# A change to a kernel

A Trainium2 kernel in raw Bass. Each change is traced through the code before it is run; then its result is given, and at the end why.

## The inputs

From the reference program:

~~~python
D_MODEL = 1024
BATCH = 1
SEQ = 2048
DEPTH = 2
RET_HEADS = 4
RET_QK_DIM = 64
RET_V_DIM = 128
RET_CHUNK = 128
MLA_HEADS = 4
MLA_Q_RANK = 384
MLA_KV_RANK = 256
MLA_NOPE_DIM = 128
MLA_ROPE_DIM = 64
MLA_V_DIM = 128
ATTN_BLOCK = 128
ROPE_DIM = 64
ROPE_BASE = 10000.0
CONV_WIDTH = D_MODEL
CONV_KERNEL = 31
EPS = 1e-6
RET_WIDTH = RET_HEADS * RET_V_DIM
MLA_WIDTH = MLA_HEADS * MLA_V_DIM
MIX_WIDTH = RET_WIDTH + MLA_WIDTH
EV_SPLITS = (RET_HEADS * RET_QK_DIM, RET_HEADS * RET_QK_DIM, RET_WIDTH, RET_WIDTH,
             MLA_Q_RANK, MLA_KV_RANK, MLA_ROPE_DIM, MLA_WIDTH)
EV_IN_WIDTH = 2 * RET_HEADS * RET_QK_DIM + 2 * RET_WIDTH + MLA_Q_RANK + MLA_KV_RANK + MLA_ROPE_DIM + MLA_WIDTH
OD_IN_WIDTH = 3 * CONV_WIDTH
N_EVEN = (DEPTH + 1) // 2
N_ODD = DEPTH // 2
kernel_name = 'hybrid_retention_mla_conformer_encoder'
~~~

The reference program's inputs, by name, type and shape:

~~~text
x: float32 [1, 2048, 1024]
c: float32 [1, 1024]
positions: int32 [1, 2048]
ada_w: float32 [2, 1024, 3072]
ada_b: float32 [2, 3072]
pre_g: float32 [2, 1024]
post_g: float32 [2, 1024]
ev_w_in: float32 [1, 1024, 2752]
ev_dec_f: float32 [1, 4]
ev_dec_b: float32 [1, 4]
ev_q_norm_g: float32 [1, 384]
ev_w_uq: float32 [1, 384, 768]
ev_kv_norm_g: float32 [1, 256]
ev_w_ukv: float32 [1, 256, 1024]
ev_w_out: float32 [1, 1024, 1024]
od_w_in: float32 [1, 1024, 3072]
od_b_in: float32 [1, 3072]
od_dw_w: float32 [1, 31, 1024]
od_dw_b: float32 [1, 1024]
od_ln_g: float32 [1, 1024]
od_ln_b: float32 [1, 1024]
od_w_out: float32 [1, 1024, 1024]
~~~

## The kernel

This version passes the check below. Parts that the changes do not touch are left out, as marked.

~~~python
import math
from contextlib import ExitStack
import concourse.bass as bass
from concourse import mybir
F32 = mybir.dt.float32
F32R = mybir.dt.float32r
I32 = mybir.dt.int32
ALU = mybir.AluOpType
ACT = mybir.ActivationFunctionType
AX = mybir.AxisListType
P = 128
D = 1024
S = 2048
NT = S // P
KD = D // P
EPS = 1e-6
H = 4
DK, DV = 64, 128
QR, KVR = 384, 256
NOPE, ROPE = 128, 64
HALF = ROPE // 2
TAPS = 31
PAD = TAPS // 2
RET_COLS = 2 * H * DK + 2 * H * DV
MLA_COLS = QR + KVR + ROPE + H * DV
SCALE = float(NOPE + ROPE) ** -0.5
BANK = 512
C_ID, C_ONE, C_FWD, C_BWD, C_IDX, C_FREQ = 0, P, 2 * P, 3 * P, 4 * P, 4 * P + 4
C_END = C_FREQ + HALF
K_C, K_ADAB, K_PRE, K_LNG, K_LNB = 0, KD, 7 * KD, 9 * KD, 10 * KD
K_ODD, O_DWB, O_BIN, O_END = 11 * KD, TAPS, TAPS + 1, TAPS + 4
K_QG = K_ODD + KD * O_END
K_KVG = K_QG + QR // P
# ... lines 34 to 37 left out
RP_END = 2560
# ... lines 39 to 48 left out
    def take(self, name, shape, dt=F32):
# ... lines 50 to 65 left out
    def sem(name):
        taken.append(nc.alloc_semaphore(name=name))
        return taken[-1]
    ctx.callback(end)
    return sem
def open_store(nc, ctx, early):
    st = Store()
    def sb(name, shape, dt=F32):
        return ctx.enter_context(nc.sbuf_tensor(name, shape, dt))
    def sb_early(name, shape, dt=F32):
        return early.enter_context(nc.sbuf_tensor(name, shape, dt))
    st.const = sb("const", [P, C_FWD])
    st.cols = sb("cols", [P, K_END])
    st.silu_c = sb("silu_c", [P, KD])
    st.gain = sb("gain", [P, 2, KD])
    st.shift = sb("shift", [P, 2, KD])
    st.gate = [sb("gate0", [P, D])]
    st.q_w = sb("q_w", [P, H, 2])
    st.k_w = sb("k_w", [P, H, 2])
    st.c_w = sb("c_w", [P, 2, H])
    st.held = ctx.enter_context(nc.semaphore("held"))
    st.neg_half = sb("neg_half", [P, 8])
    st.tail = sb("tail", [P, 8])
    st.cos = sb_early("cos", [P, NT, HALF])
    st.sin = sb_early("sin", [P, NT, HALF])
    st.table = sb_early("table", [P, C_END - C_FWD])
    st.decay = sb_early("decay", [P, H, P])
    def dram(name, shape, dt=F32):
        name = 'scratch_' + name
        return nc.dram_tensor(name, shape, dt, kind="Internal").ap()
    st.h_t = dram("h_t", [NT, P, D])
    st.ret_pack = dram("ret_pack", [NT, P, RP_END])
    st.mix = dram("mix", [S, D])
    st.q_t = dram("q_t", [H, P, S])
    st.k_t = dram("k_t", [H, P, S])
    st.qr_t = dram("qr_t", [H, ROPE, S])
    st.v = dram("v", [S, H * DV])
    st.mla_gate = dram("mla_gate", [S, H * DV])
    st.x1 = dram("x1", [S, D])
# ... lines 105 to 111 stand in the diff
        sem = counters(nc, ctx)
        NW = 5
        dec_row = sb("dec_row", [1, 2 * H])
        pos_i = sb("pos_i", [P, NT], I32)
        pos = sb("pos", [P, NT])
        ang, turns_i, turns, red, bit = turning
        low = sb("low", [P, 2 * H])
        mods = sb("mods", [P, 2 * KD])
        logit = sb("logit", [P, 2 * H])
        lg = sb("lg", [P, 2 * H])
        tiny = sb("tiny", [P, 8, 2 * H])
        expo = sb("expo", [P, H, P])
        expw = sb("expw", [P, 2 * H])
# ... lines 125 to 142 stand in the diff
        bit_ready = sem("bit_ready")
        red_step = sem("red_step")
        dec_done = sem("dec_done")
        v_step = sem("v_step")
        e_ready = sem("e_ready")
        a_step = sem("a_step")
        sq_done = sem("sq_done")
# ... lines 150 to 152 left out
        ident = st.const[:, C_ID:C_ID + P]
        ones = st.const[:, C_ONE:C_ONE + P]
        w_view = w.rearrange("(k a p) n -> k p a n", p=P, a=2)
        ada_view = ada_w.rearrange("(k p) n -> k p n", p=P)
        block = ctx.enter_context(nc.Block())
        @block.sync
        def _(sp):
            sp.dma_start(st.cols[:], cols).then_inc(small_in, 16)
            sp.dma_start(st.const[:], const[:, 0:C_FWD]).then_inc(small_in, 16)
# ... lines 162 to 174 stand in the diff
            sp.wait_ge(x_ahead[1], 16)
        @block.scalar
        def _(act):
            act.wait_ge(small_in, 80)
            act.activation(st.silu_c[:], st.cols[:, K_C:K_C + KD], ACT.Silu).then_inc(c_ready, 1)
            act.wait_ge(v_step, 3)
            act.activation(tiny[:, 1, :], tiny[:, 0, :], ACT.Exp, scale=-1.0).then_inc(a_step, 1)
            act.wait_ge(x_ahead[0], 16)
            act.activation(sq, xt[:, 0, :], ACT.Square, accum_out=ssq[:]).then_inc(sq_done, 1)
            act.wait_ge(rstd_done, 1)
            act.activation(xn[:], xt[:, 0, :], ACT.Copy, scale=rstd[:]).then_inc(xn_done, 1)
            act.wait_ge(e_ready, 1)
            act.activation(st.decay[:], expo[:], ACT.Exp)
# ... lines 188 to 201 stand in the diff
            pool.wait_ge(sq_done, 1)
            pool.tensor_scalar(ms[:], ssq[:], 1.0 / D, EPS, ALU.mult, ALU.add).then_inc(ms_done, 1)
            pool.wait_ge(ms_done, 2)
            pool.tensor_tensor(rstd[:], ms[:], st.neg_half[:, 0:1], ALU.pow).then_inc(rstd_done, 1)
            pool.wait_ge(pos_ready, 1)
            freq = st.table[:, C_FREQ - C_FWD:C_FREQ - C_FWD + HALF]
            pool.tensor_tensor(ang[:], pos[:].unsqueeze(2).broadcast_to([P, NT, HALF]),
                               freq.unsqueeze(1).broadcast_to([P, NT, HALF]), ALU.mult).then_inc(ang_ready, 1)
            angf = ang[:].rearrange("p t f -> p (t f)")
            pool.wait_ge(ang_ready, 1)
            pool.wait_ge(turn_ready, 1)
            pool.tensor_scalar(bit[:], turns[:], -6.28125, None, ALU.mult).then_inc(bit_ready, 1)
            pool.wait_ge(bit_ready, 1)
            for a in range(2):
                pool.tensor_tensor(red[:, a, :], bit[:, a, :], angf, ALU.add).then_inc(red_step, 1)
            for i, c in enumerate((-0.0019350051879882812, -3.0199159819e-07)):
                pool.wait_ge(red_step, 2 + i)
                pool.tensor_scalar(bit[:], turns[:], c, None, ALU.mult).then_inc(bit_ready, 1)
                pool.wait_ge(bit_ready, 2 + i)
                pool.tensor_tensor(red[:], red[:], bit[:], ALU.add).then_inc(red_step, 1)
            pool.wait_ge(red_step, 4)
            pool.tensor_scalar(red[:, 0, :], red[:, 0, :], 3.1415925, -3.1415925, ALU.min, ALU.max)
# ... lines 224 to 229 stand in the diff
            pe.matmul(dec_ps[:, 0:2 * H], ones[0:1, :], dec_row[:],
                      start=True, stop=True).then_inc(dec_done, 1)
# ... lines 232 to 242 stand in the diff
                return st.table[:, c - C_FWD:c - C_FWD + n]
            n = [0]
            def step(ins):
                n[0] += 1
                ins.then_inc(v_step, 1)
                dve.wait_ge(v_step, n[0])
            dve.wait_ge(small_in, 80)
            dve.wait_ge(c_ready, 1)
            def logs():
# ... lines 252 to 256 left out
                dve.wait_ge(a_step, 1)
# ... lines 258 to 267 left out
                step(dve.tensor_tensor(lg[:], low[:], u, ALU.subtract))
# ... lines 269 to 279 left out
            def folds():
                dve.wait_ge(a_step, 2)
                dve.tensor_scalar(st.decay[:], st.decay[:], float(DK) ** -0.5, None, ALU.mult)
                dve.tensor_scalar(st.k_w[:], st.k_w[:], float(DK) ** -0.5, None, ALU.mult)
            dve.tensor_copy(pos[:], pos_i[:]).then_inc(pos_ready, 1)
            logs()
            dve.wait_ge(ang_ready, 1)
            angf = ang[:].rearrange("p t f -> p (t f)")
            dve.tensor_scalar(turns_i[:, 0, :], angf, 0.15915494309189535, None, ALU.mult)
# ... lines 289 to 311 stand in the diff
            step(dve.tensor_tensor(scale1[:], mods[:, KD:2 * KD], st.cols[:, b0 + KD:b0 + 2 * KD], ALU.add))
            dve.scalar_tensor_tensor(st.gain[:, layer, :], scale1[:], 1.0,
                                     st.cols[:, K_PRE + layer * KD:K_PRE + (layer + 1) * KD], ALU.add, ALU.mult)
def project_retention(nc, st, x, xt, xn, ps_h, w_hi, w_lo, w_raw, w_in, h_hi, h_lo, pack, ahead, ada_w):
    with ExitStack() as ctx:
        def sb(name, shape, dt=F32):
            return ctx.enter_context(nc.sbuf_tensor(name, shape, dt))
        sem = counters(nc, ctx)
# ... lines 320 to 322 left out
        ht = sb("ht", [P, 2, KD, P])
        rc = sb("rc", [P, 2 * H, 2, HALF])
        rs = sb("rs", [P, 2 * H, 2, HALF])
        qk = sb("qk", [P, 2 * H, 2, HALF])
# ... lines 327 to 330 left out
        def bank(name):
            return ctx.enter_context(nc.psum_tensor(name, [P, BANK], F32))
        ps_h0, ps_h1 = ps_h
        ps_qk, ps_v, ps_g, ps_qf, ps_t, ps_kv = [
# ... lines 335 to 344 left out
        ht_ready = sem("ht_ready")
        hi_ready = sem("hi_ready")
        lo_ready = sem("lo_ready")
        h_stored = [sem(f"h_stored{i}") for i in range(2)]
        qk_done = sem("qk_done")
# ... lines 350 to 359 left out
        t_out = sem("t_out")
        st_out = sem("st_out")
        back_done = sem("back_done")
# ... lines 363 to 369 stand in the diff
        block = ctx.enter_context(nc.Block())
        @block.sync
        def _(sp):
            def load(t, s):
# ... lines 374 to 379 stand in the diff
                hold(sp, st, g_out, t + 1)
                hold(sp, st, t_out, 2 * t + 2)
                hold(sp, st, st_out, 2 * t + 2)
                sp.dma_start(st.ret_pack[NT - 1 - t], pack[s][:]).then_inc(pack_stored[s], 16)
# ... lines 384 to 392 left out
            for dst, src in ahead:
                sp.dma_start(dst, src).then_inc(ahead_in, 16)
# ... lines 395 to 405 left out
        def _(act):
            def norm(t, s, pair):
                if not (isinstance(t, int) and t < 2):
                    act.wait_ge(x_in[s], 16 * pair)
                act.activation(xn[:], xt[:, s, :], ACT.Square, accum_out=ssq[:, s:s + 1]).then_inc(ss_ready, 1)
                act.wait_ge(rstd_ready, t + 1)
                act.wait_ge(h_turned, t)
                act.activation(xn[:], xt[:, s, :], ACT.Copy, scale=rstd[:, s:s + 1]).then_inc(xn_ready, 1)
            def turn_out(t, s, pair):
                act.wait_ge(h_turned, t + 1)
                act.wait_ge(h_stored[s], 16 * pair)
                act.wait_ge(lo_ready, t)
                for k in range(KD):
                    src = (ps_h0, ps_h1)[k // 4]
                    ins = act.activation(ht[:, s, k, :], src[:, (k % 4) * P:(k % 4 + 1) * P], ACT.Identity,
                                         scale=st.gain[:, 0, k:k + 1], bias=st.shift[:, 0, k:k + 1])
                ins.then_inc(ht_ready, 1)
                act.wait_ge(ht_ready, t + 1)
                if not (isinstance(t, int) and t < 2):
                    act.wait_ge(g_done, t - 1)
                act.activation(h_hi[s][:], ht[:, s], ACT.Copy).then_inc(hi_ready, 1)
            def v_outs(t, s, pair):
                act.wait_ge(v_done, t + 1)
                act.wait_ge(pack_stored[s], 16 * pair)
                act.activation(pack[s][:, RP_V:RP_V + BANK], ps_v[:], ACT.Copy).then_inc(v_out, 1)
            def outs(t, s, pair):
                act.wait_ge(g_done, t + 1)
                act.activation(pack[s][:, RP_G:RP_G + BANK], ps_g[:], ACT.Silu).then_inc(g_out, 1)
                act.wait_ge(t_done, t + 1)
                act.activation(pack[s][:, RP_QF:RP_QF + BANK], ps_qf[:], ACT.Copy).then_inc(t_out, 1)
                act.activation(pack[s][:, RP_Q:RP_Q + BANK], ps_t[:], ACT.Copy).then_inc(t_out, 1)
            act.sem_inc(ss_ready, 1)
            act.sem_inc(xn_ready, 1)
            def split_w(j):
                act.wait_ge(w_in[j], 64)
# ... lines 441 to 447 stand in the diff
            def step(t, s, pair):
                turn_out(t + 1, 1 - s, pair + s)
                v_outs(t, s, pair)
# ... lines 451 to 457 left out
            turn_out(NT - 1, 1, NT // 2 - 1)
# ... lines 459 to 463 left out
        def _(pool):
# ... lines 465 to 469 left out
            def rotate(t):
                hold(pool, st, rope_mul, t + 1)
                hold(pool, st, t_done, t)
                pool.tensor_tensor(qk[:, :, 0], rc[:, :, 0], rs[:, :, 1], ALU.subtract)
# ... lines 474 to 477 left out
                hold(pool, st, kv_done, t)
                pool.tensor_tensor(kw[:], qk[:, H:2 * H].rearrange("p h a f -> p h (a f)").unsqueeze(2).broadcast_to([P, H, 2, DK]),
                                   st.k_w[:].unsqueeze(3).broadcast_to([P, H, 2, DK]), ALU.mult).then_inc(kw_done, 1)
# ... lines 481 to 493 stand in the diff
            for t in range(2):
                rotate(t)
                rstds(t + 2, t)
# ... lines 497 to 504 left out
        def _(dve):
            def split_lo(t, s):
                hold(dve, st, hi_ready, t + 1)
                dve.tensor_tensor(h_lo[s][:], ht[:, s], h_hi[s][:].bitcast(F32), ALU.subtract).then_inc(lo_ready, 1)
            def rope(t, tile):
                hold(dve, st, qk_done, t + 1)
                hold(dve, st, rope_done, t)
                z = ps_qk[:].rearrange("p (h a f) -> p (h a) f", h=2 * H, a=2)
                cos = st.cos[:, tile, :].unsqueeze(1).broadcast_to([P, 4 * H, HALF])
                sin = st.sin[:, tile, :].unsqueeze(1).broadcast_to([P, 4 * H, HALF])
                dve.tensor_tensor(rc[:].rearrange("p h a f -> p (h a) f"), z, cos, ALU.mult)
                dve.tensor_tensor(rs[:].rearrange("p h a f -> p (h a) f"), z, sin, ALU.mult).then_inc(rope_mul, 1)
            def states(t, s, pair):
                hold(dve, st, pack_stored[s], 16 * pair)
                hold(dve, st, back_done, t)
                dve.tensor_copy(pack[s][DK:P, RP_ST:RP_END], back[DK:P, :]).then_inc(st_out, 1)
                hold(dve, st, kv_done, t + 1)
                dve.tensor_copy(pack[s][0:DK, RP_ST:RP_END], ps_kv[0:DK, :]).then_inc(st_out, 1)
                hold(dve, st, st_out, 2 * t + 1)
                for h in range(H):
                    c = slice(h * DV, (h + 1) * DV)
                    ins = dve.scalar_tensor_tensor(back[DK:P, c], back[DK:P, c], st.c_w[DK:P, 1, h:h + 1],
                                                   ps_kv[DK:P, c], ALU.mult, ALU.add)
                ins.then_inc(back_done, 1)
# ... lines 529 to 542 stand in the diff
                hold(dve, st, gate_w_in, 16 * t + 16)
                part = st.gate[0][:, s * BANK:(s + 1) * BANK]
                if isinstance(t, int) and t < 2:
                    ins = dve.tensor_scalar(part, gate_w[:], st.silu_c[:, 0:1], None, ALU.mult)
                else:
                    hold(dve, st, gate_sum, t - 1)
                    ins = dve.scalar_tensor_tensor(part, gate_w[:], st.silu_c[:, bass.ds(pair, 1)], part, ALU.mult, ALU.add)
                ins.then_inc(gate_sum, 1)
            def step(t, s, pair):
                rope(t, NT - 1 - t)
                add_gate(t, s, pair)
                split_lo(t + 1, 1 - s)
# ... lines 555 to 560 left out
            for s in range(2):
                rope(NT - 2 + s, 1 - s)
                add_gate(NT - 2 + s, s, NT // 2 - 1)
                if s == 0:
                    split_lo(NT - 1, 1)
                states(NT - 2 + s, s, NT // 2 - 1)
        @block.tensor
# ... lines 568 to 600 stand in the diff
                qfv = qf[:].rearrange("p h a f -> p h (a f)")
                qkv = qk[:].rearrange("p (b h) a f -> p b (h a f)", h=2)
                for h in range(H):
                    pe.transpose(ps_qf[:, h * P:(h + 1) * P], qfv[:, h, :], ident)
                for b in range(H):
                    mm = pe.transpose(ps_t[:, b * P:(b + 1) * P], qkv[:, b, :], ident)
# ... lines 607 to 611 left out
                for h in range(H):
                    mm = pe.matmul(ps_kv[:, h * DV:(h + 1) * DV], kwv[:, h, :],
                                   pack[s][:, RP_V + h * DV:RP_V + (h + 1) * DV], start=True, stop=True)
# ... lines 615 to 623 left out
def project_mla(nc, st, w_in, w_uq, w_ukv, first_raw, h_hi, h_lo, pack, in_raw, kr_keep, early, k_in, q_in):
    with ExitStack() as ctx:
        def sb(name, shape, dt=F32):
            return ctx.enter_context(nc.sbuf_tensor(name, shape, dt))
        sem = counters(nc, ctx)
# ... lines 629 to 639 left out
        ht = sb("ht2", [P, KD, P])
# ... lines 641 to 658 left out
        def bank(name):
            return ctx.enter_context(nc.psum_tensor(name, [P, BANK], F32))
# ... lines 661 to 673 left out
        hi_ready = sem("hi_ready2")
        lo_ready = sem("lo_ready2")
# ... lines 676 to 714 left out
        ident = st.const[:, C_ID:C_ID + P]
# ... lines 716 to 732 left out
        def _(sp):
            def load_h(t):
                hold(sp, st, lo_ready, t)
                sp.dma_start(ht[:].rearrange("p k t -> p (k t)"), st.h_t[t]).then_inc(ht_in, 16)
            def load_pack(t, s):
                hold(sp, st, mix_ready, t - 1)
                hold(sp, st, fwd_done, t - 1)
                sp.dma_start(pack[s][:], st.ret_pack[t]).then_inc(pack_in[s], 16)
            def store_turned(t, s):
                hold(sp, st, tq_out, t + 1)
                hold(sp, st, tk_out, 2 * t + 2)
                for view, b, n in ((k_view, 4, 4), (q_view, 0, 4), (qr_view, 8, 2)):
                    src = turned[s][:, b * P:(b + n) * P]
                    sp.dma_start(view[t], src.rearrange("p (b t) -> p b t", b=n)).then_inc(turned_stored[s], 16)
            def first_group():
# ... lines 748 to 753 left out
                for half in range(2):
                    sp.dma_start(qr[half * ROPE:(half + 1) * ROPE, :], st.qr_t[0][:, 0:BANK]).then_inc(q_in, 16)
                for i, k in enumerate(ks):
                    sp.dma_start(k[:], st.k_t[0][:, i * BANK:(i + 1) * BANK]).then_inc(k_in[i], 16)
            def tile(t, s, pair):
# ... lines 759 to 765 left out
                for name, src, ready in (("mg", mg, mg_out), ("mix", mixr, mix_ready), ("v", v_sb, v_out)):
                    hold(sp, st, ready, t + 1)
                    dst = row_tiles[name][t]
# ... lines 769 to 780 left out
        def _(act):
# ... lines 782 to 823 left out
            def split_up():
                act.wait_ge(ukv_in, 16)
                for k in range(KVR // P):
                    act.activation(ukv_hi[:, k, :], ukv_raw[:, k, :], ACT.Copy,
                                   scale=st.cols[:, K_KVG + k:K_KVG + k + 1]).then_inc(up_hi, 1)
                act.wait_ge(uq_in, 16)
                for k in range(QR // P):
                    act.activation(uq_hi[:, k, :], uq_raw[:, k, :], ACT.Copy,
                                   scale=st.cols[:, K_QG + k:K_QG + k + 1]).then_inc(up_hi, 1)
# ... lines 833 to 865 left out
        def _(dve):
# ... lines 867 to 869 left out
            def tile(t, s, pair):
                cos = st.cos[:, t, :].unsqueeze(1)
                sin = st.sin[:, t, :].unsqueeze(1)
# ... lines 873 to 879 left out
                for h in range(H):
                    c = slice(h * DV, (h + 1) * DV)
                    ins = dve.scalar_tensor_tensor(fwd[0:DK, c], fwd[0:DK, c], st.c_w[0:DK, 0, h:h + 1],
# ... lines 883 to 887 left out
                for a, ps in enumerate((ps_s, ps_o)):
                    ins = dve.tensor_tensor(sd[:].rearrange("p (b a i) -> p a b i", a=2, i=P)[:, a],
# ... lines 890 to 899 left out
                for h in range(H):
                    ins = dve.bn_stats(stats[:, h, :], ps_o[:, h * DV:(h + 1) * DV])
                ins.then_inc(stats_done, 1)
                hold(dve, st, stats_done, t + 1)
                for h in range(H):
                    ins = dve.bn_aggr(mv[:, h, :], stats[:, h, :])
# ... lines 906 to 927 left out
            def turn_out(t, s, pair):
                hold(dve, st, tq_done, t + 1)
                hold(dve, st, turned_stored[s], 48 * pair)
                dve.tensor_copy(turned[s][:, 0:4 * P], ps_tq[:]).then_inc(tq_out, 1)
# ... lines 932 to 958 left out
            def project(dst, a_hi, a_lo, b_hi, b_lo, nk, done):
                for k in range(nk):
                    pe.matmul(dst, a_lo(k), b_hi(k), start=k == 0, stop=False)
                    pe.matmul(dst, a_hi(k), b_lo(k), start=False, stop=False)
                    mm = pe.matmul(dst, a_hi(k), b_hi(k), start=False, stop=k == nk - 1)
                mm.then_inc(done, 1)
# ... lines 965 to 1050 left out
def attention(nc, st, ada_w, acc, kr_keep, early_at, early, k_in, q_in, w_out, w_raw, w_lo, mix, mix_in, xt, x, x_in, out_stored):
    with ExitStack() as ctx:
        def sb(name, shape, dt=F32):
            return ctx.enter_context(nc.sbuf_tensor(name, shape, dt))
        sem = counters(nc, ctx)
# ... lines 1056 to 1068 left out
        w_hi = nc.alloc_sbuf_tensor_at("wo_hi", [P, KD, D], F32R, offset=w_hi_at)
# ... lines 1070 to 1080 left out
        ada = sb("ada2", [P, 3 * D // 2])
        mx = sb("mx", [P, QB])
        m1 = sb("m1", [P, 1])
        bias = [sb(f"bias{i}", [P, 1]) for i in range(2)]
# ... lines 1085 to 1119 left out
        ada_in = sem("next_ada_in")
# ... lines 1121 to 1123 left out
        ident = st.const[:, C_ID:C_ID + P]
# ... lines 1125 to 1484 left out
        def sb(name, shape, dt=F32):
            return ctx.enter_context(nc.sbuf_tensor(name, shape, dt))
        sem = counters(nc, ctx)
        xt = [xt0, xt1]
# ... lines 1489 to 1491 left out
        sq = high.take("sq_e", [P, D])[:]
# ... lines 1493 to 1496 left out
        mods = high.take("mods_e", [P, 2 * KD])
# ... lines 1498 to 1505 left out
        mod_turned = sem("mod_turned_e")
# ... lines 1507 to 1527 left out
        ident = st.const[:, C_ID:C_ID + P]
# ... lines 1529 to 1728 left out
def odd_in(nc, st, w_in, h_all, h_lo, h_hi, w_next, w_raw, w_hi, w_lo, tail, low, high, ps_a, ps_b, wp, o):
    with ExitStack() as ctx:
        def sb(name, shape, dt=F32):
            return ctx.enter_context(nc.sbuf_tensor(name, shape, dt))
        sem = counters(nc, ctx)
# ... lines 1734 to 1751 left out
        for c, before in ((2, whole(G, 0)[0:3]), (3, whole(G, 0)[3:4]), (4, whole(G, 1)), (5, whole(G, 2)[0:3]),
                          (6, whole(G, 2)[3:4]), (7, whole(G, 3))):
# ... lines 1754 to 1778 left out
        acc = [ps_b[:, h * HS:(h + 1) * HS] for h in range(2)]
# ... lines 1780 to 1890 left out
            def split_w(i):
                pool.wait_ge(wphi_done, i)
                pool.tensor_tensor(wp_lo[places[i]][:], wp_raw[places[i]][:], wp_hi[places[i]][:].bitcast(F32), ALU.subtract).then_inc(wplo_done, 1)
# ... lines 1894 to 1932 left out
            def split_w(i):
                act.wait_ge(wp_in[places[i]], 16 * nth(i))
                act.activation(wp_hi[places[i]][:], wp_raw[places[i]][:], ACT.Copy).then_inc(wphi_done, 1)
# ... lines 1936 to 2108 left out
        def _(pe):
            ident = st.const[:, C_ID:C_ID + P]
# ... lines 2111 to 2116 left out
            for s, (i, tb) in enumerate(SLOTS):
# ... lines 2118 to 2134 left out
                dst = ps[s % NB]
# ... lines 2136 to 2148 left out
def odd_tiles(nc, ctx, st, room, soon, ps_b, out):
    o = Store()
    def at(name, offset, shape=(P, KD, P), dt=F32):
        return nc.alloc_sbuf_tensor_at(name, list(shape), dt, offset=offset)
    def sem(name):
        return ctx.enter_context(nc.semaphore(name))
# ... lines 2155 to 2161 left out
    o.xt = [at("x_o0", soon.conv_o1, (P, D)), room.take("x_o1", [P, D])]
# ... lines 2163 to 2170 left out
    o.whi_done = sem("wzhi_done")
    o.wlo_done = sem("wzlo_done")
# ... lines 2173 to 2191 left out
def odd_out(nc, st, w_hi, w_lo, o, ps_a):
    with ExitStack() as ctx:
        sem = counters(nc, ctx)
        vt, gt, xt, nt, act_t, m_t, m_hi, m_lo, yn, res = o.vt, o.gt, o.xt, o.nt, o.act_t, o.m_t, o.m_hi, o.m_lo, o.yn, o.res
# ... lines 2196 to 2208 left out
        ident = st.const[:, C_ID:C_ID + P]
# ... lines 2210 to 2220 left out
        def _(sp):
# ... lines 2222 to 2229 left out
            def load_x(t, s):
                sp.dma_start(xt[s][:], x1_tiles[t]).then_inc(x_in[s], 16)
# ... lines 2232 to 2245 left out
        def _(act):
            def activate(t):
# ... lines 2248 to 2251 left out
                for k in range(KD):
                    ins = act.activation(act_t[:, k, :], ps_n[:, k * P:(k + 1) * P], ACT.Silu,
                                         scale=st.cols[:, K_LNG + k:K_LNG + k + 1], bias=st.cols[:, K_LNB + k:K_LNB + k + 1])
                ins.then_inc(act_done, 1)
            def split(t, s):
# ... lines 2257 to 2259 left out
                act.activation(m_hi[s][:], m_t[:], ACT.Copy).then_inc(mhi_done, 1)
# ... lines 2261 to 2269 left out
        def _(pool):
# ... lines 2271 to 2280 left out
            def tile(t, s, pair, ahead):
# ... lines 2282 to 2292 left out
                pool.tensor_tensor(res[s][:], yn[:], xt[s][:], ALU.add).then_inc(res_done, 1)
            over_tiles(pool, tile)
        @block.vector
        def _(dve):
            def norm(t):
                hold(dve, st, v_turned, t + 1)
                for n in range(2):
                    ins = dve.bn_stats(stats[:, n, :], ps_v[:, n * BANK:(n + 1) * BANK])
                ins.then_inc(stats_done, 1)
# ... lines 2302 to 2305 left out
                dve.tensor_scalar(nt[:], ps_v, mv[:, 0:1], rv[:, 1:2], ALU.subtract, ALU.mult).then_inc(n_done, 1)
            def split(t, s):
                hold(dve, st, mhi_done, t + 1)
                dve.tensor_tensor(m_lo[s][:], m_t[:], m_hi[s][:].bitcast(F32), ALU.subtract).then_inc(mlo_done, 1)
# ... lines 2310 to 2319 left out
        def _(pe):
# ... lines 2321 to 2332 left out
            def tile(t, s, pair, ahead):
                def turns():
# ... lines 2335 to 2344 left out
                for n in range(2):
                    c = slice(n * BANK, (n + 1) * BANK)
                    for k in range(KD):
                        if first and n == 0:
                            pe.wait_ge(o.wlo_done, k + 1)
# ... lines 2350 to 2357 left out
def host_arrays(inputs):
# ... lines 2359 to 2364 left out
    const = np.zeros((P, C_END), f)
# ... lines 2366 to 2372 left out
    cols = np.concatenate([
# ... lines 2374 to 2377 left out
    row = np.concatenate([a["ada_b"][0, 2 * D:], a["ada_b"][1, 2 * D:], a["post_g"].reshape(-1),
                          a["ev_dec_f"][0], a["ev_dec_b"][0]])[None, :]
    out = {"consts": const, "columns": np.ascontiguousarray(cols), "rows": np.ascontiguousarray(row),
           "positions": np.ascontiguousarray(a["positions"].reshape(NT, P).T),
           "x": a["x"][0], "ada_w": a["ada_w"]}
    for n in ("ev_w_in", "ev_w_uq", "ev_w_ukv", "ev_w_out", "od_w_in", "od_w_out"):
        out[n] = a[n][0]
    return {k: np.ascontiguousarray(v) for k, v in out.items()}
def hybrid_trunk(nc, consts, columns, rows, positions, x, ada_w, ev_w_in, ev_w_uq, ev_w_ukv, ev_w_out,
                 od_w_in, od_w_out, out):
    with ExitStack() as ctx:
        early = ExitStack()
        st = open_store(nc, ctx, early)
        st.rows = rows
        shared, weights, raws = ExitStack(), ExitStack(), ExitStack()
        shared.enter_context(nc.sbuf_tensor("to_line", [P, (lined_up(nc.sbuf_base) - nc.sbuf_base) // 4], F32))
        h_hi = [shared.enter_context(nc.sbuf_tensor(f"h_hi{i}", [P, KD, P], F32R)) for i in range(2)]
        h_lo = [shared.enter_context(nc.sbuf_tensor(f"h_lo{i}", [P, KD, P], F32R)) for i in range(2)]
        pack = []
        for i in range(2):
            early_at = nc.sbuf_base
            pack.append(shared.enter_context(nc.sbuf_tensor(f"pack{i}", [P, RP_END], F32)))
        w1_hi_at = (nc.sbuf_base + 31) // 32 * 32
        w_hi = weights.enter_context(nc.sbuf_tensor("w1_hi", [P, KD, RET_COLS], F32R))
        w1_at = (nc.sbuf_base + 31) // 32 * 32
        w_lo = weights.enter_context(nc.sbuf_tensor("w1_lo", [P, KD, RET_COLS], F32R))
        w_raw = nc.alloc_sbuf_tensor_at("w1_raw", [P, KD, RET_COLS], F32, offset=w1_at)
        xt = weights.enter_context(nc.sbuf_tensor("xt", [P, 2, D], F32))
        xn = weights.enter_context(nc.sbuf_tensor("xn", [P, D], F32))
        ps_h = [weights.enter_context(nc.psum_tensor(f"ps_h{i}", [P, BANK], F32)) for i in range(2)]
        x_pieces = [x[(NT - 1 - i) * P:(NT - i) * P, :] for i in range(2)]
        w_in = [weights.enter_context(nc.semaphore(f"w1_in{j}")) for j in range(3)]
        half = NT * HALF
        def in_w1(name, at, shape, dt=F32):
            return nc.alloc_sbuf_tensor_at(name, shape, dt, offset=w1_hi_at + 4 * at)
# ... lines 2413 to 2419 stand in the diff
        raw_at = nc.sbuf_top
        def in_raw(name, at, shape, dt=F32):
            return nc.alloc_sbuf_tensor_at(name, shape, dt, offset=raw_at + 4 * at)
        first_view = ev_w_in.rearrange("(k p) n -> p k n", p=P)
        ahead = [(first_raw[:, k:k + 4, :], first_view[:, k:k + 4, RET_COLS:RET_COLS + lora]) for k in (0, 4)]
        project_retention(nc, st, x, xt, xn, ps_h, w_hi, w_lo, w_raw, w_in, h_hi, h_lo, pack, ahead, ada_w[0])
# ... lines 2426 to 2429 left out
        first_in = [nc.alloc_sbuf_tensor_at(n, [P, BANK], F32, offset=early_at + 4 * BANK * i)
                    for i, n in enumerate(("q_st", "qr_st", "k_st0", "k_st1", "k_st2"))]
        k_in = [ctx.enter_context(nc.semaphore(f"k_in{i}")) for i in range(4)]
        q_in = ctx.enter_context(nc.semaphore("q_in"))
        project_mla(nc, st, ev_w_in, ev_w_uq, ev_w_ukv, first_raw, h_hi[::-1], h_lo[::-1], pack[::-1], back_in_raw, kr_keep, first_in, k_in, q_in)
# ... lines 2435 to 2437 left out
        KB = 1024
        ctx.enter_context(nc.sbuf_tensor("to_line2", [P, (lined_up(nc.sbuf_base) - nc.sbuf_base) // 4], F32))
        base = nc.sbuf_base
        with ExitStack() as modulation:
            acc = modulation.enter_context(nc.sbuf_tensor("mod_acc", [P, 3 * D], F32, side="right"))
            acc_at, end = nc.sbuf_top, nc.sbuf_top + 12 * KB
            w_raw, w_lo = [nc.alloc_sbuf_tensor_at(n, [P, KD, D], dt, offset=base) for n, dt in (("wo_raw", F32), ("wo_lo", F32R))]
# ... lines 2445 to 2450 left out
            w_hi, w_hi_at = attention(nc, st, ada_w[1], acc, kr_keep, early_at, first_in, k_in, q_in, ev_w_out, w_raw, w_lo,
# ... lines 2452 to 2459 left out
        xn = nc.alloc_sbuf_tensor_at("xn_e", [P, D], F32, offset=acc_at - 4 * KB)
        xt1 = nc.alloc_sbuf_tensor_at("x_e1", [P, D], F32, offset=acc_at + 8 * KB)
        ps_a, ps_b = [ctx.enter_context(nc.psum_tensor(n, [P, 4 * BANK], F32)) for n in ("ps_a", "ps_b")]
# ... lines 2463 to 2465 left out
        h_lo = nc.alloc_sbuf_tensor_at("h_left", [P, KD, S], F32R, offset=h_at)
        h_hi = nc.alloc_sbuf_tensor_at("ho_hi", [P, KD, S], F32R, offset=base)
        w_place = [P, KD, 2, D]
        w_raw = nc.alloc_sbuf_tensor_at("w_last", w_place, F32, offset=h_at)[:, :, 0, :]
        w_lo = nc.alloc_sbuf_tensor_at("w_last_lo", w_place, F32R, offset=h_at)[:, :, 0, :]
        w_hi = nc.alloc_sbuf_tensor_at("w_last_hi", w_place, F32R, offset=base)[:, :, 0, :]
# ... lines 2472 to 2499 left out
~~~

## The check

Each version is built for the chip and then run in the instruction-level simulator with its race detector on. The run must end, and the outputs must be finite and agree with the reference within bounds. A version can fail by a data race, a semaphore race, a deadlock, NaN or inf, wrong values, a read of memory that it has not written, or a refusal by the build. The simulator fills memory that was never written with NaN and refuses most reads of bytes that still belong to an earlier tile. The race detector takes semaphore waits and drains, with what follows from them, as order. Queue order serves between TensorE's matmuls and transposes, except in the row-tile case below; on another engine it does not order a compute instruction's write after an earlier compute instruction's read, whatever the distance. It also counts as data races, when nothing orders them, two engines on one PSUM bank and 32-partition quadrant, reads included; two matmuls from different row tiles of one tiling mode into one bank and quadrant; and two Pool instructions in which different Q7 cores both read or both write the same 16 partitions, the cores being counted from each operand's start partition. A wait on an engine's compute instruction covers its earlier compute instructions. Most reads of SBUF or PSUM bytes last written under another tensor's name are refused, padding included.

## Change 1, to the kernel above

~~~diff
--- before.py
+++ after.py
@@ -105,7 +105,7 @@
     st.conv = dram("conv", [KD, P, S])
     st.odd_gate = dram("odd_gate", [KD, P, S])
     return st
-def setup(nc, st, const, cols, row, positions, turning, ada_w, layer, w, w_hi, w_raw, w_in, xt, x_pieces, xn, ps_h, spare):
+def setup(nc, st, const, cols, row, positions, turning, ada_w, layer, w, w_hi, w_lo, w_raw, w_in, xt, x_pieces, xn, ps_h, spare):
     with ExitStack() as ctx:
         def sb(name, shape, dt=F32):
             return ctx.enter_context(nc.sbuf_tensor(name, shape, dt))
@@ -125,18 +125,17 @@
         expq = sb("expq", [P, H, 2])
         expk = sb("expk", [P, H, 2])
         ada = sb("ada", [P, NW, 2 * D])
-        acc = spare[:, 0:2 * D]
         scale1 = sb("scale1", [P, KD])
-        sq = acc[:, 0:D]
+        sq = spare[:, 0:D]
         ssq, ms, rstd = [sb(f"{n}_x0", [P, 1]) for n in ("ssq", "ms", "rstd")]
         dec_ps = ctx.enter_context(nc.psum_tensor("dec_ps", [P, BANK], F32))
-        acc_ps = ctx.enter_context(nc.psum_tensor("acc_ps", [P, 2 * D], F32))
+        mod_ps = ctx.enter_context(nc.psum_tensor("mod_ps", [P, BANK], F32))
         small_in = sem("small_in")
         x_ahead = [sem(f"x_ahead{i}") for i in range(2)]
         ada_in = [sem(f"ada_in{i}") for i in range(NW)]
         c_ready = sem("c_ready")
         mod_sum = sem("mod_sum")
-        mod_turned = sem("mod_turned")
+        whi_done = sem("whi_done0")
         pos_ready = sem("pos_ready")
         ang_ready = sem("ang_ready")
         turn_ready = sem("turn_ready")
@@ -162,13 +161,14 @@
             sp.dma_start(st.table[:], const[:, C_FWD:C_END]).then_inc(small_in, 16)
             sp.dma_start(dec_row[:], row[:, R_DEC:R_END]).then_inc(small_in, 16)
             sp.dma_start(pos_i[:], positions).then_inc(small_in, 16)
-            for i, src in enumerate(x_pieces):
-                sp.dma_start(xt[:, i, :], src).then_inc(x_ahead[i], 16)
+            sp.dma_start(xt[:, 0, :], x_pieces[0]).then_inc(x_ahead[0], 16)
             for k in range(KD):
                 if k >= NW:
                     sp.wait_ge(mod_sum, k - NW + 1)
                 sp.dma_start(ada[:, k % NW, :], ada_view[k][:, 0:2 * D]).then_inc(ada_in[k % NW], 16)
             for j in range(3):
+                if j == 1:
+                    sp.dma_start(xt[:, 1, :], x_pieces[1]).then_inc(x_ahead[1], 16)
                 for k in range(KD // 2):
                     sp.dma_start(w_raw[:, 2 * k:2 * k + 2, j * BANK:(j + 1) * BANK],
                                  w_view[k][:, :, j * BANK:(j + 1) * BANK]).then_inc(w_in[j], 16)
@@ -188,14 +188,13 @@
             act.activation(st.q_w[:], expq[:], ACT.Exp)
             act.activation(st.k_w[:], expk[:], ACT.Exp)
             act.activation(st.c_w[:].rearrange("p d h -> p (d h)"), expw[:], ACT.Exp).then_inc(a_step, 1)
-            act.wait_ge(red_step, 5)
-            act.activation(st.sin[:].rearrange("p t f -> p (t f)"), red[:, 0, :], ACT.Sin).then_inc(a_step, 1)
-            act.activation(st.cos[:].rearrange("p t f -> p (t f)"), red[:, 1, :], ACT.Sin).then_inc(a_step, 1)
-            act.wait_ge(a_step, 4)
             act.wait_ge(w_in[0], 64)
             for k in range(KD // 2):
                 at = slice(2 * k, 2 * k + 2), slice(0, BANK)
-                act.activation(w_hi[:, *at], w_raw[:, *at], ACT.Copy)
+                act.activation(w_hi[:, *at], w_raw[:, *at], ACT.Copy).then_inc(whi_done, 1)
+            act.wait_ge(red_step, 5)
+            act.activation(st.sin[:].rearrange("p t f -> p (t f)"), red[:, 0, :], ACT.Sin)
+            act.activation(st.cos[:].rearrange("p t f -> p (t f)"), red[:, 1, :], ACT.Sin)
         @block.gpsimd
         def _(pool):
             pool.memset(st.neg_half[:], -0.5).then_inc(ms_done, 1)
@@ -224,6 +223,10 @@
             pool.tensor_scalar(red[:, 1, :], red[:, 1, :], 1.5707963267948966, 3.1415925, ALU.add, ALU.min).then_inc(bit_ready, 1)
             pool.wait_ge(bit_ready, 4)
             pool.tensor_scalar(red[:, 1, :], red[:, 1, :], -3.1415925, None, ALU.max).then_inc(red_step, 1)
+            for k in range(1):
+                at = slice(2 * k, 2 * k + 2), slice(0, BANK)
+                pool.wait_ge(whi_done, k + 1)
+                pool.tensor_tensor(w_lo[:, *at], w_raw[:, *at], w_hi[:, *at].bitcast(F32), ALU.subtract)
         @block.tensor
         def _(pe):
             pe.wait_ge(small_in, 80)
@@ -232,11 +235,14 @@
             pe.wait_ge(xn_done, 1)
             for k in range(KD):
                 pe.transpose(ps_h[k // 4][:, (k % 4) * P:(k % 4 + 1) * P], xn[:, k * P:(k + 1) * P], ident)
-            pe.wait_ge(mod_sum, KD)
-            for m in range(2 * KD):
-                mm = pe.transpose(acc_ps[:, m * P:(m + 1) * P], acc[:, m * P:(m + 1) * P], ident)
-                if m % 4 == 3:
-                    mm.then_inc(mod_turned, 1)
+            for k in range(KD):
+                pe.wait_ge(ada_in[k % NW], 16 * (k // NW + 1))
+                if k == 0:
+                    pe.wait_ge(c_ready, 1)
+                for m in range(2 * KD):
+                    mm = pe.matmul(mod_ps[:, m * KD + k:m * KD + k + 1], ada[:, k % NW, m * P:(m + 1) * P], st.silu_c[:, k:k + 1],
+                                   start=True, stop=True)
+                mm.then_inc(mod_sum, 1)
         @block.vector
         def _(dve):
             def table(c, n):
@@ -289,23 +295,13 @@
             step(dve.tensor_scalar(turns_i[:, 1, :], angf, 0.15915494309189535, 0.25, ALU.mult, ALU.add))
             dve.tensor_copy(turns[:], turns_i[:]).then_inc(turn_ready, 1)
             exponents()
-            for k in range(KD):
-                if k == 1:
-                    folds()
-                dve.wait_ge(ada_in[k % NW], 16 * (k // NW + 1))
-                if k == 0:
-                    ins = dve.tensor_scalar(acc_ps[:], ada[:, 0, :], st.silu_c[:, 0:1], None, ALU.mult)
-                else:
-                    dve.wait_ge(mod_sum, k)
-                    if k == KD - 1:
-                        dve.wait_ge(sq_done, 1)
-                    ins = dve.scalar_tensor_tensor(acc if k == KD - 1 else acc_ps[:], ada[:, k % NW, :],
-                                                   st.silu_c[:, k:k + 1], acc_ps[:], ALU.mult, ALU.add)
-                ins.then_inc(mod_sum, 1)
-            for m in range(4):
-                dve.wait_ge(mod_turned, m + 1)
-                ins = dve.tensor_reduce(mods[:, 4 * m:4 * m + 4], acc_ps[:, m * BANK:(m + 1) * BANK].rearrange("p (a b) -> p a b", b=P),
-                                        AX.X, ALU.add)
+            folds()
+            for k in range(1, KD // 2):
+                at = slice(2 * k, 2 * k + 2), slice(0, BANK)
+                dve.wait_ge(whi_done, k + 1)
+                dve.tensor_tensor(w_lo[:, *at], w_raw[:, *at], w_hi[:, *at].bitcast(F32), ALU.subtract)
+            dve.wait_ge(mod_sum, KD)
+            ins = dve.tensor_reduce(mods[:], mod_ps[:, 0:2 * KD * KD].rearrange("p (m k) -> p m k", k=KD), AX.X, ALU.add)
             step(ins)
             b0 = K_ADAB + layer * 3 * KD
             dve.tensor_tensor(st.shift[:, layer, :], mods[:, 0:KD], st.cols[:, b0:b0 + KD], ALU.add)
@@ -363,7 +359,10 @@
         back_copied = sem("back_copied")
         pack_stored = [sem(f"pack_stored{i}") for i in range(2)]
         whi_done = sem("whi_done1")
-        wlo_done = [sem(f"wlo_done1{j}") for j in range(3)]
+        ht_first = sem("ht_first")
+        hi_first = sem("hi_first")
+        lo_first = sem("lo_first")
+        wlo_done = [sem(f"wlo_done1{j}") for j in range(1, 3)]
         ident = st.const[:, C_ID:C_ID + P]
         x_tiles = x.rearrange("(n p) d -> n p d", p=P)
         gate_blocks = ada_w[:, 2 * D:3 * D].rearrange("(k p) (a n) -> k a p n", p=P, a=2)
@@ -374,6 +373,8 @@
                 hold(sp, st, xn_ready, t - 1)
                 sp.dma_start(xt[:, s, :], x_tiles[NT - 1 - t]).then_inc(x_in[s], 16)
             def store(t, s):
+                if isinstance(t, int) and t == 0:
+                    sp.wait_ge(ht_first, 1)
                 hold(sp, st, ht_ready, t + 1)
                 sp.dma_start(st.h_t[NT - 1 - t], ht[:, s].rearrange("p k t -> p (k t)")).then_inc(h_stored[s], 16)
                 hold(sp, st, v_out, t + 1)
@@ -441,7 +442,14 @@
                 for k in range(KD // 2):
                     at = slice(2 * k, 2 * k + 2), slice(j * BANK, (j + 1) * BANK)
                     act.activation(w_hi[:, *at], w_raw[:, *at], ACT.Copy).then_inc(whi_done, 1)
-            turn_out(0, 0, 0)
+            for k in range(KD // 2):
+                ins = act.activation(ht[:, 0, k, :], ps_h0[:, k * P:(k + 1) * P], ACT.Identity,
+                                     scale=st.gain[:, 0, k:k + 1], bias=st.shift[:, 0, k:k + 1])
+            ins.then_inc(ht_first, 1)
+            act.wait_ge(ht_first, 1)
+            act.activation(h_hi[0][:, 0:KD // 2, :], ht[:, 0, 0:KD // 2], ACT.Copy).then_inc(hi_first, 1)
+            act.wait_ge(ht_ready, 1)
+            act.activation(h_hi[0][:, KD // 2:KD, :], ht[:, 0, KD // 2:KD], ACT.Copy).then_inc(hi_ready, 1)
             split_w(1)
             norm(1, 1, 0)
             split_w(2)
@@ -481,13 +489,11 @@
             def split_w(j):
                 for k in range(2):
                     at = slice(2 * k, 2 * k + 2), slice(j * BANK, (j + 1) * BANK)
-                    if j > 0:
-                        pool.wait_ge(whi_done, 4 * (j - 1) + k + 1)
+                    pool.wait_ge(whi_done, 4 * (j - 1) + k + 1)
                     pool.tensor_tensor(w_lo[:, *at], w_raw[:, *at], w_hi[:, *at].bitcast(F32),
-                                       ALU.subtract).then_inc(wlo_done[j], 1)
+                                       ALU.subtract).then_inc(wlo_done[j - 1], 1)
             pool.sem_inc(ms_ready, 1)
             pool.sem_inc(rstd_ready, 1)
-            split_w(0)
             split_w(1)
             rstds(1, 1)
             split_w(2)
@@ -529,14 +535,22 @@
             def split_w(j):
                 for k in range(2, 4):
                     at = slice(2 * k, 2 * k + 2), slice(j * BANK, (j + 1) * BANK)
-                    if j > 0:
-                        dve.wait_ge(whi_done, 4 * (j - 1) + k + 1)
+                    dve.wait_ge(whi_done, 4 * (j - 1) + k + 1)
                     dve.tensor_tensor(w_lo[:, *at], w_raw[:, *at], w_hi[:, *at].bitcast(F32),
-                                      ALU.subtract).then_inc(wlo_done[j], 1)
+                                      ALU.subtract).then_inc(wlo_done[j - 1], 1)
+            for k in range(KD // 2, KD):
+                ins = dve.tensor_scalar(ht[:, 0, k, :], ps_h1[:, (k - KD // 2) * P:(k - KD // 2 + 1) * P],
+                                        st.gain[:, 0, k:k + 1], st.shift[:, 0, k:k + 1], ALU.mult, ALU.add)
+            ins.then_inc(ht_ready, 1)
+            dve.wait_ge(hi_first, 1)
+            dve.tensor_tensor(h_lo[0][:, 0:KD // 2, :], ht[:, 0, 0:KD // 2], h_hi[0][:, 0:KD // 2, :].bitcast(F32),
+                              ALU.subtract).then_inc(lo_first, 1)
+            dve.wait_ge(ht_ready, 1)
+            dve.wait_ge(hi_ready, 1)
+            dve.tensor_tensor(h_lo[0][:, KD // 2:KD, :], ht[:, 0, KD // 2:KD], h_hi[0][:, KD // 2:KD, :].bitcast(F32),
+                              ALU.subtract).then_inc(lo_ready, 1)
             dve.memset(back[:], 0.0).then_inc(back_copied, 1)
             dve.wait_ge(back_copied, 1)
-            split_w(0)
-            split_lo(0, 0)
             split_w(1)
             split_w(2)
             def add_gate(t, s, pair):
@@ -568,33 +582,39 @@
         def _(pe):
             def turn(t):
                 pe.wait_ge(xn_ready, t + 1)
+                if isinstance(t, int) and t == 1:
+                    pe.wait_ge(ht_first, 1)
                 pe.wait_ge(ht_ready, t)
                 for k in range(KD):
                     dst = (ps_h0, ps_h1)[k // 4]
                     mm = pe.transpose(dst[:, (k % 4) * P:(k % 4 + 1) * P], xn[:, k * P:(k + 1) * P], ident)
                 mm.then_inc(h_turned, 1)
-            def project(dst, s, c, done):
+            def project(dst, s, c, done, begins=False):
                 for k in range(KD):
+                    if begins and k == KD // 2:
+                        pe.wait_ge(lo_ready, 1)
                     hi, lo = h_hi[s][:, k, :], h_lo[s][:, k, :]
                     pe.matmul(dst[:], lo, w_hi[:, k, c:c + BANK], start=k == 0, stop=False)
                     pe.matmul(dst[:], hi, w_lo[:, k, c:c + BANK], start=False, stop=False)
                     mm = pe.matmul(dst[:], hi, w_hi[:, k, c:c + BANK], start=False, stop=k == KD - 1)
                 mm.then_inc(done, 1)
             def tile(t, s, more):
-                pe.wait_ge(lo_ready, t + 1)
-                if isinstance(t, int) and t == 0:
-                    pe.wait_ge(wlo_done[0], 4)
+                begins = isinstance(t, int) and t == 0
+                if begins:
+                    pe.wait_ge(lo_first, 1)
+                else:
+                    pe.wait_ge(lo_ready, t + 1)
                 pe.wait_ge(rope_mul, t)
-                project(ps_qk, s, 0, qk_done)
+                project(ps_qk, s, 0, qk_done, begins)
                 if more:
                     turn(t + 1)
                 pe.wait_ge(v_out, t)
                 if isinstance(t, int) and t == 0:
-                    pe.wait_ge(wlo_done[1], 4)
+                    pe.wait_ge(wlo_done[0], 4)
                 project(ps_v, s, BANK, v_done)
                 pe.wait_ge(g_out, t)
                 if isinstance(t, int) and t == 0:
-                    pe.wait_ge(wlo_done[2], 4)
+                    pe.wait_ge(wlo_done[1], 4)
                 project(ps_g, s, 2 * BANK, g_done)
                 pe.wait_ge(qf_done, t + 1)
                 pe.wait_ge(t_out, 2 * t)
@@ -2413,7 +2433,7 @@
         turning = (in_w1("ang", 0, [P, NT, HALF]), in_w1("turns_i", half, [P, 2, half], I32),
                    in_w1("turns", 3 * half, [P, 2, half]), in_w1("red", 5 * half, [P, 2, half]),
                    in_w1("bit", 7 * half, [P, 2, half]))
-        setup(nc, st, consts, columns, rows, positions, turning, ada_w[0], 0, ev_w_in, w_hi, w_raw, w_in, xt, x_pieces, xn, ps_h, pack[0])
+        setup(nc, st, consts, columns, rows, positions, turning, ada_w[0], 0, ev_w_in, w_hi, w_lo, w_raw, w_in, xt, x_pieces, xn, ps_h, pack[0])
         lora = QR + KVR
         kr_keep = raws.enter_context(nc.sbuf_tensor("kr_keep", [P, S // 2], F32, side="right"))
         first_raw = raws.enter_context(nc.sbuf_tensor("first_raw", [P, KD, lora], F32, side="right"))
~~~

### Trace

1. The hunks in diff order, as facts.
   - Signature of `setup`: gains `w_lo`.
   - Tensors: `acc` is dropped and `sq = spare[:, 0:D]`. PSUM `acc_ps` (4 banks) becomes `mod_ps` (1 bank). `mod_turned` goes, `whi_done0` arrives.
   - Sync queue: piece 1 of x moves between weight column blocks 0 and 1.
   - Scalar queue: the four `w_hi` copies of block 0 move ahead of `act.wait_ge(red_step, 5)` and the two Sin activations; the wait `a_step >= 4` goes.
   - Pool: after its last `red` write, one `w_lo` subtraction (k=0).
   - PE: 16 transposes replaced by 8x16 matmuls with one output column each, plus `mod_sum` increments.
   - DVE: the modulation chain is replaced by `folds()`, three `w_lo` subtractions (k=1..3) and one reduce.
   - `project_retention`: `ht_first`, `hi_first`, `lo_first` appear; tile 0's turn-out is split between Scalar (bank `ps_h0`) and Vector (bank `ps_h1`); `wlo_done` shrinks to two; `split_w(0)` goes on both engines; PE waits change.
   - `hybrid_trunk`: passes `w_lo`.

2. `mod_ps` size. Column `m * KD + k` runs from 0 (m=0, k=0) to 15*8+7 = 127, so 128 of 512 fp32 columns are used. Each output is `[P, 1]`, from stationary `ada[:, k % NW, m*P:(m+1)*P]` ([128,128]) and moving `st.silu_c[:, k:k+1]` ([128,1]). This sums over the partition, which is the reduction that the old transpose and reduce performed. `rearrange("p (m k) -> p m k", k=KD)` with `AX.X` then sums k and gives mods[m]. Shape `[P, 16]` matches `mods`.

3. Does each `start=True` spoil the earlier columns of the bank? The Trainium skill's PSUM page says that `first_mm` clears has_written bits, not data, over bank and quadrants. No column is accumulated into, so the earlier data stays.

4. Ring of ada buffers. NW = 5, KD = 8. For k=5 the queue waits `mod_sum >= 1`, for k=7 `mod_sum >= 3`. PE increments `mod_sum` on the last matmul of each k, and matmuls complete in program order, so slot k is read out before its refill. PE needs `xn_done`, which needs `x_ahead[0]` and `ssq`; those come from DMAs issued before the ada loop. No cycle appears here.

5. `sq` in `spare`. The old `sq_done` wait in DVE protected `acc`, which overlapped `sq`; no one else among the printed lines writes `spare` in `setup` now. That removal is harmless.

6. The moved `w_hi` copies. What occupies those bytes? `turning` is built by `in_w1(name, at, ...)` at `offset=w1_hi_at + 4 * at`, and `w1_hi_at` is the 32-byte-rounded place where `w1_hi` is allocated. `half = NT * HALF` = 16*32 = 512 words. So, in words per partition: `ang` 0..511, `turns_i` 512..1535, `turns` 1536..2559, `red` 2560..3583, `bit` 3584..4607.

7. `RET_COLS` = 2*4*64 + 2*4*128 = 1536. `w_hi[:, r, 0:512]` covers words r*1536 to r*1536+511. Trip k=0 writes rows 0 and 1: words 0..511 (all of `ang`) and 1536..2047 (`turns[:, 0]`). Trip k=1 writes rows 2 and 3: words 3072..3583 (`red[:, 1]`, since `red[:, 0]` is 2560..3071) and 4608..5119 (just past `bit`). Trips k=2 and k=3 start at 6144, beyond the temporaries.

8. Who still uses these words? Pool reads `angf` in `pool.tensor_tensor(red[:, a, :], bit[:, a, :], angf, ALU.add)`, reads `turns[:]` in three multiplications, and writes `red[:, 1, :]` up to the `red_step` increment that makes 5. Scalar reads `red[:, 1, :]` for the cosine.

9. Is there an order from Pool to the copies by some other route? Before the copies, the Scalar queue now waits on `rstd_done`, `e_ready`, `w_in[0]` and earlier values. `rstd_done` is incremented by Pool before even the `ang` product, so it covers none of the reduction. `e_ready`, by its name and the DVE program, comes from `exponents()`, which sits after `turn_ready`; DVE waits `ang_ready` only. That orders Pool's write of `ang` and DVE's reading, not Pool's later reads. The body of `exponents()` is left out, but no printed increment or wait there takes `red_step` or `bit_ready`.

10. Does `w_in[0] >= 64` carry it? The sync queue issues those DMAs after waits on `mod_sum`, up to 3. `mod_sum` comes from PE, which waited `xn_done`, `ada_in` and `c_ready`. `xn_done` goes back to `rstd_done`, again before Pool's reduction. So no Pool instruction past `rstd_done` is ordered before the copies, beyond what `ang_ready` passes through DVE.

11. The old order was `act.wait_ge(red_step, 5)`, the Sin pair and `act.wait_ge(a_step, 4)`, all ahead of the copies. Those are exactly the lines that now stand after them. Scalar's copy k=0 therefore writes `ang` and `turns` with Pool's reads unordered, and copy k=1 writes `red[:, 1]` with Pool's writes unordered.

12. Could the late weights hide it? The weights follow 8 ada blocks, so Pool may well have finished by the clock. The race detector takes order from waits, not from times, so the pair is still reported, at copy k=0. Even in that lucky timing the cosine then reads `red[:, 1]` bytes last written as `w1_hi` by copy k=1: a refused read, or finite nonsense. In the opposite timing Pool overwrites `w_hi` rows 2. Both come after the first conflicting access.

13. `w_lo` over `w_raw`. They share an address, and `w_lo[:, *at]` is written in place from the same elements after `whi_done >= k + 1`, so Scalar's read is done. Pool takes k=0, DVE 1..3: all four pairs are covered.

14. `project_retention` start. Scalar's first half waits `ht_first`; its second half waits `ht_ready >= 1` from DVE. Later Scalar increments of `ht_ready` follow that wait, so it is single-file. DVE waits `hi_first` and `hi_ready` before the subtractions; PE waits `lo_first`, then `lo_ready >= 1` at k=4. `turn(1)` waits both `ht_first` and `ht_ready >= 1` before rewriting the two banks. The store waits `ht_first` too. Nothing open is found here; `wlo_done[j - 1]` and PE's indices 0 and 1 agree.

15. Weighing. The unordered overlap of `w_hi` with `ang`, `turns` and `red` holds on every schedule and is met at the first copy, ahead of the cosine's read of foreign bytes (G) or wrong rotation tables (F). The forecast is a data race between Scalar's moved `w_hi` copy and Pool's angle reduction.

Verdict before the run: it fails with a data race (chance of passing: 3 in 100).

### Result

The version failed with a data race.

~~~text
RaceCondition: Single-core race (core 0)
WRITE(w1_hi) without proper synchronization with prior op READ(ang_50) which is Pool instruction #12, but this WRITE is only synchronized with Pool instructions through #9.
Prior Instruction I-126 :  PL TensorTensor out=[dt.float32@red_53_set+512:[[1024, 128], [1, 512]]] in=[dt.float32@bit_54_set+512:[[1024, 128], [1, 512]], dt.float32@ang_50_set:[[512, 128], [1, 512]]] op=AluOpType.add  update:S[red_step]++1
Current Instruction I-105 : ACT Activation wait:S[w1_in0]>=64 out=[dt.float32r@w1_hi_set:[[12288, 128], [1536, 2], [1, 512]]] in=[dt.float32@w1_raw_49_set:[[12288, 128], [1536, 2], [1, 512]], 0, 1, 0] func=ActivationFunctionType.Copy  update:S[whi_done0]++1
~~~

## Trying a fix

Step 11 found this fault: I-105 is copy k=0 of `w1_hi`, and I-126, Pool #12, is the second `angf` addition; coverage stops at #9. A repair must separate their bytes: only columns from 512 stay unwritten in `setup`, so placement there keeps the early copies.

~~~diff
--- before.py
+++ after.py
@@ -2431,7 +2431,7 @@
         def in_w1(name, at, shape, dt=F32):
             return nc.alloc_sbuf_tensor_at(name, shape, dt, offset=w1_hi_at + 4 * at)
-        turning = (in_w1("ang", 0, [P, NT, HALF]), in_w1("turns_i", half, [P, 2, half], I32),
-                   in_w1("turns", 3 * half, [P, 2, half]), in_w1("red", 5 * half, [P, 2, half]),
-                   in_w1("bit", 7 * half, [P, 2, half]))
+        turning = (in_w1("ang", BANK, [P, NT, HALF]), in_w1("turns_i", RET_COLS + BANK, [P, 2, half], I32),
+                   in_w1("turns", 2 * RET_COLS + BANK, [P, 2, half]), in_w1("red", 3 * RET_COLS + BANK, [P, 2, half]),
+                   in_w1("bit", 4 * RET_COLS + BANK, [P, 2, half]))
         setup(nc, st, consts, columns, rows, positions, turning, ada_w[0], 0, ev_w_in, w_hi, w_lo, w_raw, w_in, xt, x_pieces, xn, ps_h, pack[0])
         lora = QR + KVR
~~~

The temporaries take words 512..1023, 2048..3071, 3584..4607, 5120..6143 and 6656..7679, inside the 12288 words of `w1_hi`. Every copy of block 0 writes only columns 0..511 of a row, so none meets them, and the Sin pair may follow. Columns from 512 are overwritten only in `project_retention`, as some of these bytes were before. The remaining risk is a hidden second fault in the split turn-out or the one-column matmuls; the printed waits there appear sufficient. Chance of passing: 85 in 100.

The patched version passed the check.

The pass confirms that the temporaries and block 0's copies no longer meet; the patched version was not run on a chip. This cures the fault and adds no wait. The early copies and the rest of the change stay, and the check found nothing else to mend. "A repair must separate their bytes" is too strong: the old `red_step` and `a_step` waits before the copies would also do, at the cost of the move.

## Why change 1 failed

By the check, only waits and drains order two engines' accesses to the same bytes, whatever the tensors' names. Before the change, the wait for `red_step` ahead of the copies supplied that order.

A chip is harmed too (not run). If Pool finishes first, copy k=1 overwrites `red[:, 1]` before the cosine activation reads it. If Pool is late, it computes with weights or writes into `w_hi`.

The trace in hindsight. Steps 7 to 11 decided it: the word ranges, then the missing order, then the moved `red_step` wait. Steps 7 to 10 hold. Step 11 is false in one detail: `act.wait_ge(a_step, 4)` does not stand after the copies, since the change deletes it together with the `a_step` increments of the Sin pair.

Step 9 rested on the left-out `exponents()` and on the name `e_ready`; the message's limit settles that the wait covered no later Pool instruction. Step 12's overwritten cosine input is absent from the patched version, because `red` now lies in columns that block 0's copies do not write. That version keeps the new modulation matmuls and the split turn-out, so its pass supports steps 2 to 4, 13 and 14 as far as the check goes.

To carry over. When a write is moved ahead of a wait, list every tensor whose bytes it overlaps, and check that a remaining wait or drain, with what follows from it, still orders before that write every read and write of those bytes that must come first.
